# A change to a kernel

A Trainium2 kernel in raw Bass for eight cores. Each change is traced through the code before it is run; then its result is given, and at the end why.

## The inputs

From the reference program:

~~~python
D_MODEL = 2048
BATCH = 8
SEQ = 2048
DEPTH = 2
DEC_BATCH = 8
DEC_SEQ = 16
PAST_LEN = 2048
CHUNK = 64
EPS = 1e-6
A_WIDTH = 1024
A_GROUPS = 4
A_GROUP_DIM = A_WIDTH // A_GROUPS
A_CHUNK = 128
B_HEADS = 16
B_Q_RANK = 512
B_KV_RANK = 512
B_NOPE = 128
B_ROPE = 64
B_VDIM = 128
B_QK = B_NOPE + B_ROPE
B_WIDTH = B_HEADS * B_VDIM
ATTN_SCALE = B_QK ** -0.5
ROPE_BASE = 10000.0
Q_BLOCK = 128
C_WIDTH = 1024
C_CONV = 3
N_BRANCH = 3
IN_SIZES = (A_WIDTH, A_WIDTH, A_WIDTH,
            B_Q_RANK, B_KV_RANK, B_ROPE, B_WIDTH,
            C_WIDTH, C_WIDTH, C_WIDTH, C_WIDTH,
            N_BRANCH * D_MODEL)
IN_SPLITS = tuple(sum(IN_SIZES[:i + 1]) for i in range(len(IN_SIZES) - 1))
N_IN = sum(IN_SIZES)
kernel_name = 'hybrid_chunk_streaming_encoder_step'
def setup_inputs(seed: int = 0) -> dict:
    key = jax.random.key(seed)
    ks = jax.random.split(key, 24)
    def nrm(k, shape, scale):
        return jax.random.normal(k, shape, jnp.float32) * scale
    def gain(k, shape):
        return 1.0 + 0.05 * jax.random.normal(k, shape, jnp.float32)
    return {
        'x_prompt': nrm(ks[0], (BATCH, SEQ, D_MODEL), 1.0),
        'x_sample': nrm(ks[1], (DEC_BATCH, DEC_SEQ, D_MODEL), 1.0),
        'cache_ckv': nrm(ks[2], (DEPTH, DEC_BATCH, PAST_LEN, B_KV_RANK), 1.0),
        'cache_kpe': nrm(ks[3], (DEPTH, DEC_BATCH, PAST_LEN, B_ROPE), 1.0),
        'state_conv': nrm(ks[4], (DEPTH, DEC_BATCH, C_CONV - 1, C_WIDTH), 1.0),
        'norm_gain': gain(ks[5], (DEPTH, D_MODEL)),
        'w_in': nrm(ks[6], (DEPTH, D_MODEL, N_IN), D_MODEL ** -0.5),
        'a_v_gain': gain(ks[7], (DEPTH, A_WIDTH)),
        'a_ws': nrm(ks[8], (DEPTH, A_GROUPS, A_CHUNK, A_CHUNK), A_CHUNK ** -0.5),
        'a_bias': 1.0 + 0.1 * jax.random.normal(ks[9], (DEPTH, A_GROUPS, A_CHUNK), jnp.float32),
        'b_q_gain': gain(ks[10], (DEPTH, B_Q_RANK)),
        'b_w_qb': nrm(ks[11], (DEPTH, B_Q_RANK, B_HEADS * B_QK), B_Q_RANK ** -0.5),
        'b_kv_gain': gain(ks[12], (DEPTH, B_KV_RANK)),
        'b_kr_gain': gain(ks[13], (DEPTH, B_ROPE)),
        'b_w_kvb': nrm(ks[14], (DEPTH, B_KV_RANK, B_HEADS * (B_NOPE + B_VDIM)), B_KV_RANK ** -0.5),
        'b_qn_gain': gain(ks[15], (DEPTH, B_NOPE)),
        'b_qr_gain': gain(ks[16], (DEPTH, B_ROPE)),
        'b_kn_gain': gain(ks[17], (DEPTH, B_NOPE)),
        'c_conv_w': nrm(ks[18], (DEPTH, C_CONV, C_WIDTH), C_CONV ** -0.5),
        'w_pa': nrm(ks[19], (DEPTH, A_WIDTH, D_MODEL), A_WIDTH ** -0.5),
        'w_pb': nrm(ks[20], (DEPTH, B_WIDTH, D_MODEL), B_WIDTH ** -0.5),
        'w_pc': nrm(ks[21], (DEPTH, C_WIDTH, D_MODEL), C_WIDTH ** -0.5),
        'w_out': nrm(ks[22], (DEPTH, D_MODEL, D_MODEL), D_MODEL ** -0.5),
    }
~~~

## The kernel

This version passes the check below. Parts that the changes do not touch are left out, as marked.

~~~python
import bisect
import collections
import numpy as np
import concourse.bass as bass
import concourse.mybir as mybir
from concourse.bass_utils import run_bass_kernel_spmd
F32 = mybir.dt.float32
BF16 = mybir.dt.bfloat16
AF = mybir.ActivationFunctionType
ALU = mybir.AluOpType
D = 2048
EPS = 1e-6
SCALE = 192 ** -0.5
TS = [1040, 1024]
CHS = [[(0, 352), (352, 344), (696, 344)], [(0, 512), (512, 512)]]
C_AU, C_AV, C_AZ, C_CQ, C_CKV, C_KPE, C_BZ = 0, 1024, 2048, 3072, 3584, 4096, 4160
C_CH, C_CB, C_CC, C_CZ, C_G = 6208, 7232, 8256, 9280, 10304
NSLOT = 8
# ... lines 19 to 31 left out
BLOCKS = block_names()
BIDX = {b: i for i, b in enumerate(BLOCKS)}
# ... lines 34 to 84 left out
class Sched:
# ... lines 86 to 104 left out
        self.mode = None
# ... lines 106 to 139 left out
    def deps(self, E, st, reads, writes, rk=(), wk=(), extra=()):
        need = {}
        def add(kv, kind):
            k, v = kv
            if (k == E and E == 'pe') or (k, v) == st:
                return
            if need.get(k, 0) < v:
                need[k] = v
# ... lines 148 to 151 left out
            elif ap.tensor.name.startswith('ps'):
# ... lines 153 to 162 left out
            elif ap.tensor.name.startswith('ps'):
# ... lines 164 to 170 left out
        for k in rk:
            b = self.dram.setdefault(k, [None, {}])
            if b[0]:
                add(b[0], 'raw')
            b[1][st[0]] = max(b[1].get(st[0], 0), st[1])
        for k in wk:
            b = self.dram.setdefault(k, [None, {}])
            if b[0]:
                add(b[0], 'waw')
            for kv in b[1].items():
                add(kv, 'war')
            self.dram[k] = [st, {}]
        for kv in extra:
            add(kv, 'raw')
        at = 0.0
# ... lines 186 to 192 left out
    def op(self, E, fn, reads, writes, inc=True, hold=0.3, lag=0.1, mode=None):
        st = (E, self.cnt[E] + 1)
        at = max(self.t[E], self.deps(E, st, reads, writes))
        if mode is not None:
# ... lines 197 to 207 left out
    def dma(self, Q, out, in_, key, rk=(), wk=(), slow=False, us=None):
        if key not in self.dkeys:
            name = 'd%d' % len(self.dkeys)
            self.dkeys[key] = name
            self.sem[name] = self.nc.alloc_semaphore(name)
        name = self.dkeys[key]
        c = self.dcount.get(name, 0)
        st = (name, c + 16)
        at = self.deps(Q, st, [in_], [out], rk, wk, [(name, c)] if c else [])
        if us is not None:
            self.t[Q] = max(self.t[Q], at) + 0.1
            self.fin[st] = self.t[Q] + us
        self.dcount[name] = c + 16
        if self.dry:
            return
        kw = dict(allow_slow_non_contiguous=True) if slow else {}
        self.E[Q].dma_start(out=out, in_=in_, **kw).then_inc(self.sem[name], 16)
# ... lines 225 to 229 left out
class Fifo:
    def __init__(self, tiles):
        self.free_ = collections.deque(tiles)
    def get(self):
        assert self.free_, 'pool is empty'
# ... lines 235 to 239 left out
        self.S, self.ps = S, ps
# ... lines 241 to 244 left out
        return sorted(self.S.bank_ready(self.ps[b]) for b in self.free_)[n - 1] if n else 0.0
# ... lines 246 to 254 left out
        self.banks, self.reads, self.writes, self.pools, self.cond, self.after = banks, reads, writes, pools, cond, after
class Layout:
    pass
def allocate(nc):
    L = Layout()
    L.base = {}
    end = nc.sbuf_usable_end
    start = (nc.sbuf_base + 31) // 32 * 32
    class Region:
        def __init__(self, lo, hi):
            self.at, self.hi = lo, hi
        def tile(self, name, shape, dt, at=None):
            n = mybir.dt.size(dt)
            for s in shape[1:]:
                n *= s
            off = self.at if at is None else at
            t = nc.alloc_sbuf_tensor_at(name, list(shape), dt, offset=off)
            L.base[t.name] = off
            if at is None:
                self.at = (off + n + 31) // 32 * 32
                assert self.at <= self.hi, (name, self.at, self.hi)
            return t
    A = Region(start, end)
    RB = 16 * 1040 * 2
    R0 = A.at
    L.R = [A.tile('R%d' % i, [128, 16, 1040], BF16) for i in range(3)]
    L.Rf = [A.tile('R%df' % i, [128, 8, 1040], F32, at=R0 + i * RB) for i in range(3)]
    L.yc = A.tile('yc', [128, 8, 1040], BF16)
    ya_at = A.at
    L.ya = A.tile('ya', [128, 8, 1040], BF16)
    L.W = [A.tile('W%d' % i, [128, 2048], BF16) for i in range(NSLOT)]
    kp_at = A.at
    L.kp = [A.tile('kp%d' % i, [128, 2064], BF16) for i in range(2)]
# ... lines 288 to 294 stand in the diff
        setattr(L, name, A.tile(name, shape, dt))
    scr = A.at
    x_at = (end - 3 * 8320) // 32 * 32
    def region_set(parity):
        return [Region(scr, end), Region(ya_at, ya_at + RB // 2), Region(R0 + (1 - parity) * RB + RB // 2, R0 + (2 - parity) * RB)]
    def place(regs, items):
        out = {}
        for name, shape, dt in items:
            n = mybir.dt.size(dt)
            for s in shape[1:]:
                n *= s
            for r in regs:
                if r.at + n <= r.hi:
                    out[name] = r.tile(name, shape, dt)
                    break
            else:
                raise AssertionError(('no room', name, [r.hi - r.at for r in regs]))
        return out
    def setof(name, count, shape, dt):
        return [('%s%d' % (name, i), shape, dt) for i in range(count)]
    L.B = []
    L.S = []
    L.P3 = []
    for p in range(4):
        par, t0 = p % 2, p < 2
        items = [('tabC', [128, 1040], F32), ('tabS', [128, 1040], F32)] + setof('F', 6, [128, 512], F32) + [('tabK', [128, 1040], F32)]
# ... lines 321 to 330 left out
        d = place(regs, items)
        k_at = L.base[d['tabK'].name]
        d.update(place([Region(k_at, k_at + 4160)] + regs, setof('P', 7 if t0 else 6, [128, 512], BF16)))
        L.B.append(d)
        L.S.append(None)
        if t0:
# ... lines 337 to 339 left out
            for r in region_set(par):
                at = r.at
                for lo, t in busy:
                    if r.at <= lo < r.hi:
                        regs.append(Region(at, lo))
# ... lines 345 to 348 left out
                regs.append(Region(at, r.hi))
# ... lines 350 to 352 left out
            L.S[-1] = place(regs, items)
        h_at = R0 + (1 - par) * RB
        d = {'vn': Region(h_at, h_at + RB).tile('vn', [128, 9, 1024], BF16)}
        free = [Region(h_at + 18432, h_at + RB), Region(scr, x_at)]
        d.update(place(free, [('avg', [128, 1024], F32), ('ssv', [128, 16], F32), ('junk', [128, 256], BF16)] + setof('avs', 2, [16, 256], F32)
                       + [('Sa', [128, 1024], BF16)] + setof('sl', 4, [128, 520], BF16) + setof('ct', 5, [128, 520], F32)))
        L.P3.append(d)
    L.P4 = place([Region(scr, x_at)], [('Sa', [128, 1024], BF16)] + setof('sg', 3, [128, 1040], BF16) + setof('ct', 5, [128, 520], F32))
    L.P4.update(place([Region(kp_at, kp_at + 8320)], setof('acc', 2, [128, 1040], F32)))
    L.X = place([Region(x_at, end)], setof('xs', 3, [128, 8, 520], BF16))
    L.PN = []
    for d in L.B:
        at = L.base[d['vcur0'].name]
        assert at >= scr + 12480 and at == L.base[L.B[0]['vcur0'].name] and L.base[d['vcur1'].name] == at + 4096
        L.PN.append(place([Region(at, at + 8192)], [('accx', [128, 1040], F32)] + setof('rsx', 1, [128, 512], F32)))
# ... lines 368 to 374 stand in the diff
    def din(name, shape):
        return nc.dram_tensor(name, list(shape), F32, kind="ExternalInput").ap()
    def dout(name, shape):
        return nc.dram_tensor(name, list(shape), F32, kind="ExternalOutput").ap()
    xt = [din("x0", [16, 128, 1040]), din("x1", [16, 128, 1024])]
    wst = din("wst", [2, len(BLOCKS), 128, 2048])
# ... lines 381 to 384 left out
    cwc_d = din("cwc_d", [128, 2, 3, 8]); wsT_d = din("wsT_d", [2, 128, 4, 128]); bias_d = din("bias_d", [2, 1, 512]); avg_d = din("avg_d", [2, 1024])
# ... lines 386 to 395 left out
    L = allocate(nc)
    ps = [nc.alloc_psum_tensor("ps%d" % i, [128, 512], F32) for i in range(8)]
    S = Sched(nc, L.base)
    def emit(plan):
        S.reset()
        S.dry = plan is None
        order = []
        def mm(out, lhsT, rhs, start, stop, inc=None, skip=False):
            n = 1
            for d in out.shape[1:]:
                n *= d
            mode = (1 if lhsT.shape[0] <= 64 else 0, 1 if out.shape[0] <= 64 else 0)
            hold = max(n / 2400, 0.11) * (4 if lhsT.dtype == F32 else 1)
            if mode[1] and not start and lhsT.shape[0] == 128:
                hold = 0.01
            S.op('pe', lambda e: e.matmul(out, lhsT=lhsT, rhs=rhs, start=start, stop=stop, skip_group_check=skip), [lhsT, rhs], [out],
                 stop if inc is None else inc, hold, 0.2, mode)
# ... lines 413 to 417 left out
        def act(out, in_, func, bias=None, scale=1.0, accum=None):
            kw = {}
            r = [in_]
            if bias is not None:
# ... lines 422 to 425 left out
            if accum is not None:
                kw['accum_out'] = accum
            S.op('act', lambda e: e.activation(out=out, in_=in_, func=func, scale=scale, **kw), r, [out] + ([accum] if accum is not None else []),
                 hold=0.06 + size(in_) / 1200, lag=0.12)
        def tt(out, a, b, op, eng='dve'):
            S.op(eng, lambda e: e.tensor_tensor(out=out, in0=a, in1=b, op=op), [a, b], [out], hold=0.1 + size(a) / (960 if eng == 'dve' else 300), lag=0.06)
# ... lines 432 to 434 left out
        def ts(out, a, s1, s2, op0, op1, eng='dve'):
            S.op(eng, lambda e: e.tensor_scalar(out=out, in0=a, scalar1=s1, scalar2=s2, op0=op0, op1=op1),
                 [a] + [s for s in (s1, s2) if not isinstance(s, float)], [out], hold=0.16 + size(a) / 960, lag=0.06)
        def tsm(out, a, s, eng='dve'):
            ts(out, a, s, 1.0, ALU.mult, ALU.mult, eng)
        def rsq(t, eps):
            ts(t, t, eps, 1.0, ALU.add, ALU.mult, 'pool')
            p, n = t.shape
            tt(t, t, L.nhalf[0:p, 0:n], ALU.pow, 'pool')
        def cp(out, a, eng='dve'):
            S.op(eng, lambda e: e.tensor_copy(out=out, in_=a), [a], [out], hold=0.1 + size(a) / 960, lag=0.06)
        def memset(ap, v, eng='dve'):
            S.op(eng, lambda e: e.memset(ap, v), [], [ap])
        W = Layout()
        W.live = {}
# ... lines 450 to 456 stand in the diff
                s = W.free.popleft()
                W.loaded[key] = s
# ... lines 459 to 465 stand in the diff
                    W.live[key] = 0
                    order.append(key)
                return L.W[0]
            assert key in W.loaded, ('no slot for', key, W.loaded)
            return L.W[W.loaded[key]]
        def done(key):
            if plan is None:
                return
            W.free.append(W.loaded.pop(key))
            w_issue()
# ... lines 476 to 489 left out
        def when(w):
            if w.cond is not None and not w.cond():
# ... lines 492 to 496 left out
            if t is None:
                return None
            if w.after is not None:
# ... lines 500 to 518 left out
        def run(order_, filler=None, reserve=0):
            while True:
# ... lines 521 to 525 left out
                for i, (w, fn) in enumerate(fins):
                    t = when(w)
                    if t is not None and (best is None or t < best[0]):
                        best = (t, i, None)
                    if t is not None and t + HOP <= now:
                        break
                if not (best and best[0] + HOP <= now):
                    for st in streams:
# ... lines 534 to 536 left out
                        if t is not None and (best is None or t < best[0]):
                            best = (t, None, st)
                        if t is not None and t + HOP <= now:
                            break
                    if filler is not None and not filler[0].over and filler[1]() > reserve and not (best and best[0] + HOP <= now):
                        t = when(filler[0].want)
                        if t is not None and (best is None or t < best[0]):
                            best = (t, None, filler[0])
                if best is None:
                    assert not fins and all(st.over for st in streams), 'no step can start'
                    return
                if best[1] is not None:
                    fins.pop(best[1])[1]()
                else:
                    best[2].step()
        def group(out, K, lhs, rhs, step=True):
            for k in range(K):
# ... lines 554 to 561 stand in the diff
        memset(L.ones[:, :], 1.0)
        memset(L.onesf[:, :], 1.0)
        memset(L.ones0[:, :], 0.0)
        memset(L.ones0[:, 0:32], 1.0)
        memset(L.avg32[:, :], 1.0 / 32)
        memset(L.mean128[:, :], 1.0 / 128)
        memset(L.mean64[:, :], 0.0)
        memset(L.mean64[0:64, 0:64], 1.0 / 64)
        memset(L.mean64[64:128, 64:128], 1.0 / 64)
# ... lines 571 to 579 stand in the diff
            return lambda n: (a[:, n] if n < 8 else L.Rf[2][:, n - 8])
        sqp = Fifo([L.P5['sqf0'], L.P5['sqf1']])
# ... lines 582 to 590 stand in the diff
                act(q[:, 0:w], x, AF.Square)
                tt(acc, acc, q[:, 0:w], ALU.add, eng)
                sqp.put(q)
        def xnorm(p, l, c0, w):
# ... lines 595 to 601 stand in the diff
            G.put(b)
            for k in range(16):
                stt(xn[:, k, c0:c0 + w], X(k)[:, c0:c0 + w], L.ngc[:, l, k:k + 1], r[:, 0:w], ALU.mult, ALU.mult)
            XN[p] += 1
        def load_x(ti, p):
            for i in range(2):
                a = L.Rf[1 - p % 2] if i == 0 else L.Rf[2]
                for c0, w in CHS[ti]:
                    S.dma('sp', a[:, :, c0:c0 + w], xt[ti][8 * i:8 * i + 8, :, c0:c0 + w].rearrange("n p t -> p n t"), ('xl', i, c0))
        def run_pass(p, ti, l, nxt):
            T = TS[ti]
            CH = CHS[ti]
# ... lines 614 to 629 left out
            def wb(b):
                return (l, p, b)
            def wv(b, n):
                return need(wb(b))[:, :].rearrange("p (k n) -> p k n", n=n)
            def xr_(c0, w):
                return lambda k: xn[:, k, c0:c0 + w]
# ... lines 636 to 652 stand in the diff
                    for j in range(4):
                        yield Want(2, reads=[xn[:, :, c0:c0 + w]], pools=[(Fp, 3)], cond=lambda: XN[p] > ci)
                        v = wv((which, j), 128)
                        b = G.get()
                        bs.append(b)
                        group(ps[b][:, 0:w], 16, lambda k: v[:, k, :], xr_(c0, w), step=False)
                        if c0 + w == T:
                            done(wb((which, j)))
                        if j == 0:
                            acc = Fp.get()
                            act(acc[:, 0:w], ps[b][:, 0:w], AF.Square)
                        else:
                            q = Fp.get()
                            act(q[:, 0:w], ps[b][:, 0:w], AF.Square)
                            tt(acc[:, 0:w], acc[:, 0:w], q[:, 0:w], ALU.add)
                            Fp.put(q)
                    def fin(c0=c0, w=w, bs=bs, acc=acc):
                        b = G.get()
                        mm(ps[b][:, 0:w], L.onesf[:, :], acc[:, 0:w], True, True)
                        Fp.put(acc)
# ... lines 673 to 675 left out
                        for j in range(4):
                            src = ps[bs[j]][:, 0:w]
                            if out is None:
                                stt(dst[:, j, c0:c0 + w], src, gain[:, l, j:j + 1], r[:, 0:w], ALU.mult, ALU.mult)
                            else:
                                o = Fp.get()
                                stt(o[:, 0:w], src, gain[:, l, j:j + 1], r[:, 0:w], ALU.mult, ALU.mult)
                                S.dma('sp', out[l, j, :, c0:c0 + w], o[:, 0:w], 'o_' + o.name, us=4)
# ... lines 684 to 688 left out
                    fins.append((Want(1, reads=[acc[:, 0:w]], pools=[(Fp, 1)], cond=lambda: XN[p] == nc_), fin))
            def kpe():
                for ci, (c0, w) in enumerate(CH):
# ... lines 692 to 697 left out
                    def fin(c0=c0, w=w, b=b, q=q):
                        b2 = G.get()
                        mm(ps[b2][0:64, 0:w], L.mean64f[0:64, :], q[0:64, 0:w], True, True)
# ... lines 701 to 704 left out
                        tt(q[0:64, 0:w], ps[b][0:64, 0:w], B['tabK'][0:64, c0:c0 + w], ALU.mult)
                        tt(u[0:64, 0:w], ps[b][64:128, 0:w], B['tabK'][64:128, c0:c0 + w], ALU.mult)
                        G.put(b)
                        tt(q[0:64, 0:w], q[0:64, 0:w], u[0:64, 0:w], ALU.add)
                        tt(u[0:64, 0:w], q[0:64, 0:w], r[0:64, 0:w], ALU.mult)
                        S.dma('sp', o_kpe[ti][l, :, c0:c0 + w], u[0:64, 0:w], 'o_' + u.name, us=4)
                        n = min(c0 + w, 1024) - c0
                        for lo, a, m in ((kbase + c0, 0, n), (2048, n, w - n)):
                            if m > 0:
                                act(L.kp[0][0:64, lo:lo + m], u[0:64, a:a + m], AF.Copy)
                                act(L.kp[1][64:128, lo:lo + m], u[0:64, a:a + m], AF.Copy)
# ... lines 716 to 719 left out
                        if t0 and c0 + w == T:
                            S.dma('sp', kpsc[l], L.kp[0][0:64, 0:1024], 'kp0', wk=[('kp', l)], us=4)
# ... lines 722 to 727 left out
            def headnorm(b, w, meanm, gain, out, then):
# ... lines 729 to 731 left out
                tsm(f[:, 0:w], ps[b][:, 0:w], gain)
                G.put(b)
                def fin():
                    b2 = G.get()
                    mm(ps[b2][:, 0:w], meanm, q[:, 0:w], True, True)
# ... lines 737 to 740 left out
                    tt(out, f[:, 0:w], r[:, 0:w], ALU.mult)
# ... lines 742 to 745 left out
            def pre_v(pr):
                vt = B['vcur%d' % (pr % 2)]
                ok = lambda: N['ckv'] == nc_ and N['pv'] >= 2 * pr - 2
                for s2 in range(4):
                    yield Want(2, reads=[ckT[:, :, s2 * 256:s2 * 256 + 256]], cond=ok)
                    if s2 == 0 and not t0:
                        S.dma('sp', B['vpast%d' % (pr % 2)][:, :, :].rearrange("p s d -> p (s d)"), Vsc[l, pr], 'vl%d' % (pr % 2), rk=[('V', l, pr)], us=5)
# ... lines 753 to 758 left out
                    if s2 % 2:
                        cp(o, ps[b][:, :])
# ... lines 761 to 764 left out
                    if s2 == 3 and t0:
                        S.dma('sp', Vsc[l, pr], vt[:, :, :].rearrange("p s d -> p (s d)"), 'vs%d' % (pr % 2), wk=[('V', l, pr)], us=5)
# ... lines 767 to 883 left out
            def pv():
# ... lines 885 to 893 left out
                for _ in range(natt):
# ... lines 895 to 903 left out
                    if first:
                        mm(ps[d][:, :], L.ones0[:, :], pt[:, :], True, False, inc=True, skip=True)
# ... lines 906 to 911 left out
                    if last:
                        hi, lo = HL.get()
                        cp(hi[:, :], ps[d][:, :])
                        tt(lo[:, :], ps[d][:, :], hi[:, :], ALU.subtract)
# ... lines 916 to 918 left out
                        def fin(h=h, q0=q0, hi=hi, lo=lo, o=o):
                            b = G.get()
                            mm(ps[b][:, :], L.avg32[:, :], hi[:, :], True, False)
                            mm(ps[b][:, :], L.avg32[:, :], lo[:, :], False, True)
# ... lines 923 to 927 left out
                            tt(yb[:, h, q0:q0 + 512], ps[o][:, :], r[:, :], ALU.mult)
# ... lines 929 to 933 left out
            def conv(c):
                hc, tf = B['hc%d' % (c % 2)], B['tf']
                parts = [(2, 0, 512), (514, 512, 512)] + ([(1028, 1024, 16)] if t0 else [])
                for a, o, w in parts:
                    bg.append((c, lambda a=a, w=w: tsm(tf[:, 0:w], hc[:, a:a + w], L.cwc[:, l, 2, c:c + 1])))
                    bg.append((c, lambda a=a, w=w: stt(tf[:, 0:w], hc[:, a - 1:a - 1 + w], L.cwc[:, l, 1, c:c + 1], tf[:, 0:w], ALU.mult, ALU.add)))
                    bg.append((c, lambda a=a, o=o, w=w: stt(yc[:, c, o:o + w], hc[:, a - 2:a - 2 + w], L.cwc[:, l, 0, c:c + 1], tf[:, 0:w], ALU.mult, ALU.add)))
                def states():
                    cp(L.cst[:, l, c, :], hc[:, 1024:1026])
                    cp(L.cst32[:, c, :], hc[:, 1042:1044] if t0 else hc[:, 1024:1026])
                    if c == 7:
                        S.dma('sp', o_conv[1 if t0 else 0, l], L.cst32[:, :, :], 'cst32', us=4)
                bg.append((c, states))
            def branch_c():
                for c in range(8):
# ... lines 949 to 958 left out
                    if t0:
                        memset(hc[:, 0:2], 0.0)
                        cp(hc[:, 1026:1028], L.scv[:, l, c, :])
                    else:
                        cp(hc[:, 0:2], L.cst[:, l, c, :])
                    for c0, w in CH:
# ... lines 965 to 969 left out
                        tt(hc[:, 2 + c0:2 + c0 + n], ps[b][:, 0:n], B['chs'][:, c0:c0 + n], ALU.mult)
                        if n < w:
                            tt(hc[:, 1028:1044], ps[b][:, n:w], B['chs'][:, 1024:1040], ALU.mult)
# ... lines 973 to 976 left out
                    for c0, w in CH:
# ... lines 978 to 982 left out
                        tt(yc[:, c, c0:c0 + w], ps[b][:, 0:w], yc[:, c, c0:c0 + w], ALU.mult)
# ... lines 984 to 994 left out
            Q = L.P3[p]
            H = T // 2
            subs = [(0, 260), (260, 260)] if t0 else [(0, 512)]
            fq = collections.deque()
            def fill(n):
                for _ in range(min(n, len(fq))):
                    fq.popleft()()
            def drain():
                while fq:
                    fq.popleft()()
            ready = set()
            def prep(key, Z):
                y = ('sum',) + key
                def half(i):
                    def fn():
                        x0, x1 = need(wb(key + (0,))), need(wb(key + (1,)))
                        o = 1024 * i
                        tt(need(wb(y))[:, o:o + 1024], x1[:, o:o + 1024], x0[:, 1024 - o:2048 - o], ALU.add)
                    return fn
                def diff():
                    x0, x1 = need(wb(key + (0,))), need(wb(key + (1,)))
                    tt(x1[:, :], x1[:, :], x0[:, :], ALU.subtract)
                def both():
# ... lines 1018 to 1024 stand in the diff
                return [lambda: tt(x6, b11, b12, ALU.add), lambda: tt(x7, b21, b22, ALU.add), lambda: tt(x1, b11, b22, ALU.add),
                        lambda: tt(d21, b21, b11, ALU.subtract), lambda: tt(d12, b12, b22, ALU.subtract)]
            def quad(key, Z, CT, x, xs, use, nxt_):
                if key not in ready:
                    drain()
# ... lines 1030 to 1033 left out
                def prod(bs, lhs, rhs, first):
                    for b, (s, w) in zip(bs, subs):
                        for k in range(8):
                            mm(ps[b][:, 0:w], lhs(k), rhs(k, s, w), first and k == 0, k == 7, skip=not first)
                def part(out, a, b, op):
                    for i, (s, w) in enumerate(subs):
                        tt(out[:, s:s + w], ps[a[i]][:, 0:w], b[:, s:s + w], op)
                def copy(bs):
                    t = CT.get()
                    for b, (s, w) in zip(bs, subs):
                        act(t[:, s:s + w], ps[b][:, 0:w], AF.Copy)
                        G.put(b)
                    return t
                def banks():
                    return [G.get() for _ in subs]
# ... lines 1049 to 1054 stand in the diff
                c = banks()
# ... lines 1056 to 1073 stand in the diff
                part(t, z, t1, ALU.subtract)
                use(0, 1, t)
                fill(1)
                prod(q, lambda k: x1[:, 0, k, :], lambda k, s, w: xs[2][:, k, s:s + w], False)
                part(t1, q, t1, ALU.add)
                give(q)
                use(0, 0, t1)
                fill(1)
                prod(z, lambda k: x1[:, 1, k, :], lambda k, s, w: xs[1][:, k, s:s + w], False)
                done(wb(key + (1,)))
# ... lines 1084 to 1096 stand in the diff
            S.dma('sp', Q['avg'][:, :], avg_d[l].partition_broadcast(128), 'avg')
            tsm(Q['avg'][:, :], Q['avg'][:, :], 16.0)
            vn = Q['vn']
            for g in range(4):
                vv = [wv(('av', g, i), 256) for i in range(2)]
                banks_ = []
                ss = Q['ssv']
                tiles = [(s, s * 128, 128) for s in range(8)] + ([(8, 1024, 16)] if t0 else [])
                for s, a, m in tiles:
# ... lines 1106 to 1110 left out
                    if s % 2 == 1 or s == 8:
# ... lines 1112 to 1114 left out
                        fill(1)
                for i in range(2):
                    done(wb(('av', g, i)))
                if g == 3:
                    drain()
# ... lines 1120 to 1124 left out
                for s, a, m in tiles:
                    src = ps[banks_[s // 2]][0:m, (s % 2) * 256:(s % 2) * 256 + 256]
                    gn = Q['avg'][0:m, g * 256:(g + 1) * 256]
                    if s < 8:
                        stt(vn[0:m, s, g * 256:(g + 1) * 256], src, ss[0:m, s:s + 1], gn, ALU.mult, ALU.mult)
                    else:
                        o = Q['avs%d' % (g % 2)]
                        stt(o[:, :], src, ss[0:m, s:s + 1], gn, ALU.mult, ALU.mult)
                        S.dma('sp', o_av[l, :, g * 256:(g + 1) * 256], o[:, :], 'avs%d' % (g % 2))
                        cp(vn[0:m, 8, g * 256:(g + 1) * 256], o[:, :])
# ... lines 1135 to 1138 left out
            def gated(dst, m):
                def use(i, h, t):
# ... lines 1141 to 1144 left out
                    def fn():
                        tt(o, o, s[:, 0:H], ALU.mult)
                        SL.put(s)
                    fq.append(fn)
# ... lines 1149 to 1154 left out
            def use_au(m):
                def use(i, h, t):
                    o = ya[:, 2 * m + i, h * H:h * H + H]
                    def fn():
                        tt(o, t[:, 0:H], o, ALU.mult)
                        CT.put(t)
                    fq.append(fn)
                return use
            for key in zs:
                w, m = key
                use = gated(yc, m) if w == 'cz' else gated(yb, m) if w == 'bz' else use_az(m) if w == 'az' else use_au(m)
                quad(key, Q, CT, xn, xs, use, after[key])
            drain()
            for c in range(8):
# ... lines 1169 to 1175 stand in the diff
                        mm(ps[b][:, i * 128:(i + 1) * 128], vn[:, s, c * 128:(c + 1) * 128], L.wsmT[:, l, g, :], False, i == 3)
                    tick()
                    tt(ya[:, c, half * 512:half * 512 + 512], ps[b][:, :], ya[:, c, half * 512:half * 512 + 512], ALU.mult)
# ... lines 1179 to 1185 stand in the diff
            SG = Fifo([L.P4['sg%d' % i] for i in range(3)])
            CT = Fifo([L.P4['ct%d' % i] for i in range(5)])
            acc = [L.P4['acc%d' % i] for i in range(2)]
            for m in range(8):
                for k, K, wn, y in ((0, 8, 'pa', ya), (2, 8, 'pc', yc), (1, 16, 'pb', yb)):
# ... lines 1191 to 1195 left out
                    for i in range(2):
# ... lines 1197 to 1200 left out
                        for c0, w in CH:
                            b = G.get()
                            group(ps[b][:, 0:w], K, lambda q: w_[:, q, :], lambda q: y[:, q, c0:c0 + w])
                            o = acc[i][:, c0:c0 + w]
                            if k == 0:
                                tt(o, ps[b][:, 0:w], sg[i][:, c0:c0 + w], ALU.mult)
                                G.put(b)
                            else:
                                t = CT.get()
                                tt(t[:, 0:w], ps[b][:, 0:w], sg[i][:, c0:c0 + w], ALU.mult)
                                G.put(b)
                                tt(o if k == 2 else hT[:, 2 * m + i, c0:c0 + w], o, t[:, 0:w], ALU.add)
                                CT.put(t)
                            fill(1)
# ... lines 1215 to 1221 left out
            src = xt[ti] if l == 0 else xmid[ti]
            inq = []
            def load_r(n):
                t = XR.get()
                S.dma('sp', t[:, 0:T], src[n], 'r_' + t.name, rk=[('xm', ti, n)])
# ... lines 1227 to 1232 left out
            for fn in reversed(hmix[3:5]):
                fq.appendleft(fn)
# ... lines 1235 to 1237 left out
            if l == 1 and nxt:
                load_x(nti, p + 1)
            X = xf(p + 1)
            def store(n, t):
                if l == 0:
                    S.dma('sp', xmid[ti][n], X(n)[:, 0:T], ('xs', n % 4), wk=[('xm', ti, n)])
                else:
                    S.dma('sp', yo[ti][n], t[:, 0:T], 'y_' + t.name)
                XR.put(t)
            def outproj(n, u, c0, w, t, eng):
                if l == 0:
                    tt(X(n)[:, c0:c0 + w], u, t[:, c0:c0 + w], ALU.add)
                    stat(p + 1, X(n)[:, c0:c0 + w], n, c0, w, eng)
                else:
                    tt(t[:, c0:c0 + w], u, t[:, c0:c0 + w], ALU.add)
            def use_wo(m, xr2, eng):
                def use(i, h, t):
                    def fn():
                        outproj(2 * m + i, t[:, 0:H], h * H, H, xr2[i], eng)
                        CT.put(t)
                    fq.append(fn)
                return use
            for m in range(6):
# ... lines 1261 to 1264 left out
                drain()
                if l == 1 and nxt:
                    for n in (2 * m, 2 * m + 1):
                        for c0, w in CHS[nti]:
                            stat(p + 1, X(n)[:, c0:c0 + w], n, c0, w, 'pool')
# ... lines 1270 to 1274 left out
            if l == 1 and nxt:
                for n in last:
                    for c0, w in CHS[nti]:
                        stat(p + 1, X(n)[:, c0:c0 + w], n, c0, w, 'dve')
            vs = {n: wv(('wn', n), 128) for n in last}
            tl = {n: inq.pop(0) for n in last}
            todo = list(CHS[nti]) if nxt else []
            for ci, (c0, w) in enumerate(CH):
# ... lines 1283 to 1287 left out
                while todo and todo[0][0] + todo[0][1] <= c0 + w:
# ... lines 1289 to 1291 left out
                    else:
                        fins.append((Want(1, reads=[L.PN[p + 1]['accx'][:, a:a + z]]), lambda a=a, z=z: xnorm(p + 1, nl, a, z)))
# ... lines 1294 to 1296 left out
        def sweep_load(p, l, c4):
            i = c4 % 2
            Z = L.B[p] if i == 0 else L.S[p]
            S.dma('pool', Z['ctm%d' % i][:, :, :], ctm_d[l, :, c4 * 4:c4 * 4 + 4, :], 'ctm%d' % i)
            S.dma('pool', Z['cfm%d' % i][:, :, :], cfm_d[l, :, :, c4 * 512:c4 * 512 + 512], 'cfm%d' % i)
            S.dma('pool', Z['kpc%d' % i][0:64, :], kpc_d[l, :, c4 * 512:c4 * 512 + 512], 'kpc%d' % i)
        def sample_sweep(p, l, ckT, yb, wb, wv):
            B = L.B[p]
            Z = dict(L.S[p])
# ... lines 1306 to 1312 left out
            for h in range(16):
# ... lines 1314 to 1316 left out
                for k in range(4):
                    mm(ps[qb[k // 2]][:, (k % 2) * 256 + h * 16:(k % 2) * 256 + h * 16 + 16], v[:, h % 4, k * 128:(k + 1) * 128], B['qsn'][:, h, :],
# ... lines 1319 to 1321 left out
            for i in range(2):
                cp(Z['qab'][:, 2 * i:2 * i + 2, :].rearrange("p k t -> p (k t)"), ps[qb[i]][:, :])
# ... lines 1324 to 1327 left out
            for k in range(4):
                o = pt[0:16, k * 128:(k + 1) * 128]
                S.op('pe', lambda e: e.transpose(out=o, in_=ckT[:, k, 1024:1040], identity=L.ident[:, :]), [ckT[:, k, 1024:1040], L.ident[:, :]], [o])
            cp(Z['ctn'][:, :], pt[0:16, 0:512])
            G.put(b)
            NT = 17
            def tilev(i):
# ... lines 1335 to 1338 left out
                return (16, lambda k: ckT[:, k, 1024:1040], L.kp[0][:, 2048:2064], lambda k: Z['ctn'][:, k * 128:(k + 1) * 128])
# ... lines 1340 to 1356 left out
            def scores(i):
                m, cf, kp, _ = tilev(i)
# ... lines 1359 to 1361 left out
                for k in range(4):
                    mm(ps[b][0:m, 0:256], cf(k), Z['qab'][:, k, :], k == 0, k == 3, inc=False, skip=True)
                mm(ps[b][0:m, 256:512], kp, B['qsp'][:, :, :].rearrange("p h t -> p (h t)"), False, True, skip=True)
                t = Z['tS%d' % (i % 2)]
                stt(t[0:m, :].rearrange("p (h t) -> p h t", t=16), ps[b][0:m, 0:256].rearrange("p (h t) -> p h t", t=16), float(128 ** 0.5),
                    ss[0:m, :].unsqueeze(2).to_broadcast([m, 16, 16]), ALU.mult, ALU.mult)
                tt(t[0:m, :], ps[b][0:m, 256:512], t[0:m, :], ALU.add)
                G.put(b)
                act(Z['PS%d' % (i % 3)][0:m, :], t[0:m, :], AF.Exp, scale=SCALE)
            def context(i):
# ... lines 1372 to 1374 left out
                for k in range(4):
                    mm(ps[cb[k // 2]][:, (k % 2) * 256:(k % 2) * 256 + 256], ct(k), pr, i == 0 and k % 2 == 0, i == NT - 1, inc=i == NT - 1, skip=True)
                mm(ps[db][:, 0:256], L.ones[0:m, :], pr, i == 0, i == NT - 1, inc=True, skip=True)
# ... lines 1378 to 1393 left out
            for k in range(4):
                tt(Z['ctxn'][:, k, :], ps[cb[k // 2]][:, (k % 2) * 256:(k % 2) * 256 + 256], r[:, :], ALU.mult)
# ... lines 1396 to 1399 left out
            for h in range(16):
                v = wv(('vv', h // 4), 512)
                o = (h % 4) * 128
                for k in range(4):
                    mm(ps[b][:, h * 16:h * 16 + 16], v[:, k, o:o + 128], Z['ctxn'][:, k, h * 16:h * 16 + 16], h == 0 and k == 0, k == 3,
                       skip=True)
                if h % 4 == 3:
# ... lines 1407 to 1430 stand in the diff
            S.finish('sp')
        return order
    with nc.Block() as block:
        @block.sync
        def _(sync_eng):
# ... lines 1436 to 1439 left out
def _tables():
    half = 32
    inv = (np.float32(10000.0) ** (-np.arange(half, dtype=np.float32) / np.float32(half))).astype(np.float32)
    C = np.zeros((2, 128, 1040), np.float32)
    Sn = np.zeros((2, 128, 1040), np.float32)
    K = np.zeros((2, 128, 1040), np.float32)
    for t in range(2):
        pos = np.concatenate([t * 1024 + np.arange(1024), 2048 + np.arange(16)]).astype(np.float32)
        ang = (pos[:, None] * inv[None, :]).astype(np.float32)
        c, s = np.cos(ang).astype(np.float32).T, np.sin(ang).astype(np.float32).T
# ... lines 1450 to 1454 left out
def _pack(w_in, w_qb, w_kvb, w_pa, w_pb, w_pc, w_out):
# ... lines 1456 to 1464 left out
    for l in range(2):
        qb = w_qb[l].reshape(512, 16, 192)
        kvb = w_kvb[l].reshape(512, 16, 256)
        for b in BLOCKS:
# ... lines 1469 to 1502 left out
            out[l, BIDX[b]] = rows(w)
    return out
def kernel(x_prompt, x_sample, cache_ckv, cache_kpe, state_conv,
# ... lines 1506 to 1519 left out
    shared = dict(
        wst=_pack(f(w_in), f(b_w_qb), f(b_w_kvb), f(w_pa), f(w_pb), f(w_pc), f(w_out)),
        ngc_d=col(norm_gain, 16), kvg_d=col(b_kv_gain, 4), qg_d=col(b_q_gain, 4), qng_d=f(f(b_qn_gain).T), kng_d=f(f(b_kn_gain).T),
        qrc_d=f(np.stack([np.concatenate([qr, qr], 1).T, np.concatenate([qsw, qsw], 1).T], axis=2)),
        krc_d=f(np.concatenate([kr, ksw], 1).T),
        cwc_d=f(f(c_conv_w).reshape(2, 3, 8, 128).transpose(3, 0, 1, 2)),
        wsT_d=f(f(a_ws).transpose(0, 3, 1, 2)), bias_d=f(a_bias).reshape(2, 1, 512), avg_d=f(a_v_gain), rC=C, rS=Sn, rK=K)
# ... lines 1527 to 1529 left out
    for b in range(8):
        m = dict(shared)
        m['x0'] = f(np.concatenate([xp[b, 0:1024], xs[b]], axis=0).T.reshape(16, 128, 1040))
        m['x1'] = f(xp[b, 1024:2048].T.reshape(16, 128, 1024))
# ... lines 1534 to 1538 left out
    R = run_bass_kernel_spmd(nc, maps, core_ids=list(range(8))).results
    g = lambda b, n: np.asarray(R[b][n], dtype=np.float32)
    yp, ys, kvp, kvs, pep, pes, cvp, cvs, av = [], [], [], [], [], [], [], [], []
    for b in range(8):
        y0, y1 = g(b, 'y0').reshape(2048, 1040).T, g(b, 'y1').reshape(2048, 1024).T
# ... lines 1544 to 1557 left out
~~~

## The check

Each version is built for the chip and then run in the instruction-level simulator with its race detector on. The run must end, and the outputs must be finite and agree with the reference within bounds. A version can fail by a data race, a semaphore race, a deadlock, NaN or inf, wrong values, a read of memory that it has not written, or a refusal by the build. The simulator fills memory that was never written with NaN and refuses most reads of bytes that still belong to an earlier tile. The race detector takes semaphore waits and drains, with what follows from them, as order. Queue order serves between TensorE's matmuls and transposes, except in the row-tile case below; on another engine it does not order a compute instruction's write after an earlier compute instruction's read, whatever the distance. It also counts as data races, when nothing orders them, two engines on one PSUM bank and 32-partition quadrant, reads included; two matmuls from different row tiles of one tiling mode into one bank and quadrant; and two Pool instructions in which different Q7 cores both read or both write the same 16 partitions, the cores being counted from each operand's start partition. A wait on an engine's compute instruction covers its earlier compute instructions. Most reads of SBUF or PSUM bytes last written under another tensor's name are refused, padding included.

## Change 1, to the kernel above

~~~diff
--- before.py
+++ after.py
@@ -288,7 +288,7 @@
     A.at = kp_at + 8320
     for name, shape, dt in (('ones', [128, 128], BF16), ('ones0', [128, 128], BF16), ('avg32', [128, 128], BF16), ('mean128', [128, 128], BF16), ('mean64', [128, 128], BF16), ('onesf', [128, 128], F32),
                             ('mean64f', [128, 64], F32),
-                            ('ident', [128, 128], BF16), ('wsmT', [128, 2, 4, 128], BF16), ('biasr', [128, 512], BF16), ('cst', [128, 2, 8, 2], BF16),
+                            ('ident', [128, 128], BF16), ('wsmT', [128, 2, 4, 128], BF16), ('biasr', [128, 2, 512], BF16), ('cst', [128, 2, 8, 2], BF16),
                             ('cst32', [128, 8, 2], F32), ('ngc', [128, 2, 16], F32), ('kvgc', [128, 2, 4], F32), ('qgc', [128, 2, 4], F32),
                             ('qngc', [128, 2], F32), ('kngc', [128, 2], F32), ('qrc', [128, 2, 2], F32), ('krc', [128, 2], F32),
                             ('cwc', [128, 2, 3, 8], F32), ('epsc', [128, 1], F32), ('nhalf', [128, 16], F32), ('scv', [128, 2, 8, 2], BF16)):
@@ -368,7 +368,7 @@
     L.P5 = place([Region(scr, at), Region(at + 8192, end)], setof('xr', 4, [128, 1040], F32) + setof('sqf', 2, [128, 520], F32) + [('Sa', [128, 1024], BF16)]
                  + setof('ct', 4, [128, 520], F32))
     L.H = place([Region(L.base[L.yc.name], ya_at + RB // 2), Region(kp_at, kp_at + 8320)], setof('hs', 5, [128, 8, 520], BF16))
-    L.C0 = place([Region(scr, end)], [('iot', [128, 128], F32), ('tril', [128, 128], F32), ('wsr', [128, 4, 128], F32), ('b32', [64, 512], F32)])
+    L.C0 = place([Region(scr, end)], [('iot', [128, 128], F32), ('tril', [128, 128], F32), ('wsr0', [128, 4, 128], F32), ('wsr1', [128, 4, 128], F32), ('b32', [64, 2, 512], F32), ('accy', [128, 1040], F32)])
     return L
 def build():
     nc = bass.Bass("TRN2", target_bir_lowering=False, dynamic_dma_scratch_size=4096)
@@ -450,7 +450,7 @@
         W.free = collections.deque(range(NSLOT))
         W.next = 0
         W.loaded = {}
-        def w_issue():
+        def w_issue(rk=()):
             while plan is not None and W.free and W.next < len(plan):
                 key = plan[W.next]
                 W.next += 1
@@ -459,7 +459,7 @@
                 l, b = key[0], key[2]
                 if b[0] == 'sum':
                     continue
-                S.dma('pool', L.W[s][:, :], wst[l, BIDX[b]], 'W%d' % s)
+                S.dma('pool', L.W[s][:, :], wst[l, BIDX[b]], 'W%d' % s, rk=rk)
         def need(key):
             if plan is None:
                 if key not in W.live:
@@ -554,8 +554,13 @@
                 mm(out, lhs(k), rhs(k), k == 0, k == K - 1)
             if step:
                 tick()
-        w_issue()
         C0 = L.C0
+        for i, a in ((0, L.Rf[1]), (1, L.Rf[2])):
+            for j in (0, 4):
+                S.dma('sp', a[:, j:j + 4, 0:352], xt[0][8 * i + j:8 * i + j + 4, :, 0:352].rearrange("n p t -> p n t"), ('xo', i, j), wk=[('open', i, j)])
+        for c0, w in CHS[0][1:]:
+            for i, a in ((0, L.Rf[1]), (1, L.Rf[2])):
+                S.dma('sp', a[:, :, c0:c0 + w], xt[0][8 * i:8 * i + 8, :, c0:c0 + w].rearrange("n p t -> p n t"), ('xl', i, c0))
         S.op('pool', lambda e: e.iota(C0['iot'][:, :], [[1, 128]], base=0, channel_multiplier=-1, allow_small_or_imprecise_dtypes=True), [], [C0['iot'][:, :]])
         S.op('dve', lambda e: e.tensor_single_scalar(out=L.ident[:, :], in_=C0['iot'][:, :], scalar=0.0, op=ALU.is_equal), [C0['iot'][:, :]], [L.ident[:, :]])
         S.op('dve', lambda e: e.tensor_single_scalar(out=C0['tril'][:, :], in_=C0['iot'][:, :], scalar=0.0, op=ALU.is_ge), [C0['iot'][:, :]], [C0['tril'][:, :]])
@@ -571,9 +576,14 @@
         memset(L.mean64f[:, :], 1.0 / 64)
         memset(L.epsc[:, :], EPS)
         memset(L.nhalf[:, :], -0.5)
-        memset(L.biasr[:, :], 0.0)
+        memset(L.biasr[:, :, :], 0.0)
         for t, d in ((L.ngc, ngc_d), (L.kvgc, kvg_d), (L.qgc, qg_d), (L.qngc, qng_d), (L.kngc, kng_d), (L.qrc, qrc_d), (L.krc, krc_d), (L.cwc, cwc_d)):
-            S.dma('sp', t.ap() if hasattr(t, 'ap') and callable(t.ap) else t[:], d, 'c_' + t.name)
+            S.dma('act', t.ap() if hasattr(t, 'ap') and callable(t.ap) else t[:], d, 'c_' + t.name)
+        w_issue([('open', i, j) for i in range(2) for j in (0, 4)])
+        for l in range(2):
+            S.dma('sp', C0['wsr%d' % l][:, :, :], wsT_d[l], 'wsr%d' % l)
+            for r in (0, 32):
+                S.dma('sp', C0['b32'][r:r + 1, l, :], bias_d[l], 'b32%d%d' % (l, r))
         S.dma('pool', L.scv[:], scv_d, 'c_scv')
         def xf(p):
             a = L.Rf[1 - p % 2]
@@ -582,9 +592,10 @@
         XN = collections.Counter()
         begun = set()
         def stat(p, x, n, c0, w, eng='dve'):
-            acc = L.PN[p]['accx'][:, c0:c0 + w]
-            if n < 2 and (p, c0) not in begun:
-                begun.add((p, c0))
+            two = p == 0 and eng == 'pool'
+            acc = (C0['accy'] if two else L.PN[p]['accx'])[:, c0:c0 + w]
+            if n < 2 and (p, c0, two) not in begun:
+                begun.add((p, c0, two))
                 act(acc, x, AF.Square)
             else:
                 q = sqp.get()
@@ -595,7 +606,9 @@
             X = xf(p)
             xn = L.R[p % 2]
             b = G.get()
-            mm(ps[b][:, 0:w], L.onesf[:, :], L.PN[p]['accx'][:, c0:c0 + w], True, True)
+            if p == 0:
+                mm(ps[b][:, 0:w], L.onesf[:, :], C0['accy'][:, c0:c0 + w], True, False)
+            mm(ps[b][:, 0:w], L.onesf[:, :], L.PN[p]['accx'][:, c0:c0 + w], p != 0, True)
             r = L.PN[p]['rsx0']
             act(r[:, 0:w], ps[b][:, 0:w], AF.Ln, bias=L.epsc[:, 0:1], scale=1.0 / D)
             act(r[:, 0:w], r[:, 0:w], AF.Exp, scale=-0.5)
@@ -636,17 +649,17 @@
             def rsqrt(r, src, scale, eps):
                 act(r, src, AF.Ln, bias=eps, scale=scale)
                 act(r, r, AF.Exp, scale=-0.5)
-            memset(L.kp[0][64:128, :], 0.0)
-            memset(L.kp[1][0:64, :], 0.0)
+            memset(L.kp[0][64:128, :], 0.0, 'pool')
+            memset(L.kp[1][0:64, :], 0.0, 'pool')
             S.dma('sp', B['tabK'][:, 0:T], rK[ti, :, 0:T], 'tabK', us=4)
             S.dma('sp', B['tabC'][:, 0:T], rC[ti, :, 0:T], 'tabC', us=4)
             S.dma('sp', B['tabS'][:, 0:T], rS[ti, :, 0:T], 'tabS', us=4)
             if not t0:
                 S.dma('sp', L.kp[0][0:64, 0:1024], kpsc[l], 'kp0', rk=[('kp', l)], us=4)
                 S.dma('sp', L.kp[1][64:128, 0:1024], kpsc[l], 'kp1', rk=[('kp', l)], us=4)
-            tsm(B['tabK'][:, 0:T], B['tabK'][:, 0:T], L.krc[:, l:l + 1])
-            tsm(B['tabC'][:, 0:T], B['tabC'][:, 0:T], L.qrc[:, l, 0:1])
-            tsm(B['tabS'][:, 0:T], B['tabS'][:, 0:T], L.qrc[:, l, 1:2])
+            tsm(B['tabK'][:, 0:T], B['tabK'][:, 0:T], L.krc[:, l:l + 1], 'pool')
+            tsm(B['tabC'][:, 0:T], B['tabC'][:, 0:T], L.qrc[:, l, 0:1], 'pool')
+            tsm(B['tabS'][:, 0:T], B['tabS'][:, 0:T], L.qrc[:, l, 1:2], 'pool')
             def latent(which, gain, dst, out):
                 for ci, (c0, w) in enumerate(CH):
                     bs = []
@@ -1018,7 +1031,7 @@
                     x0 = need(wb(key + (0,)))
                     tt(Z['Sa'][:, :], x0[:, 0:1024], x0[:, 1024:2048], ALU.add)
                     ready.add(key)
-                fq.extend([half(0), half(1), diff, both])
+                return [half(0), half(1), diff, both]
             def mixes(x, xs):
                 b11, b12, b21, b22 = x[:, 0:8, 0:H], x[:, 0:8, H:T], x[:, 8:16, 0:H], x[:, 8:16, H:T]
                 x1, x6, x7, d21, d12 = xs
@@ -1049,6 +1062,8 @@
                 def give(bs):
                     for b in bs:
                         G.put(b)
+                ahead = prep(*nxt_) if nxt_ is not None else []
+                fq.extend(ahead[0:3])
                 a = banks()
                 prod(a, lambda k: y[:, 0, k, :], lambda k, s, w: x[:, 8 + k, H + s:H + s + w], True)
                 t1 = copy(a)
@@ -1056,18 +1071,17 @@
                 prod(c, lambda k: y[:, 1, k, :], lambda k, s, w: x[:, k, s:s + w], True)
                 done(wb(('sum',) + key))
                 t2 = copy(c)
+                drain()
                 z = banks()
                 prod(z, lambda k: sa[:, k, :], lambda k, s, w: xs[0][:, k, s:s + w], True)
                 part(t1, z, t1, ALU.subtract)
-                if nxt_ is not None:
-                    prep(*nxt_)
-                fill(3)
+                fq.extend(ahead[3:])
+                fill(1)
                 q = banks()
                 prod(q, lambda k: x0[:, 0, k, :], lambda k, s, w: xs[3][:, k, s:s + w], True)
                 t = CT.get()
                 part(t, q, t2, ALU.add)
                 use(1, 0, t)
-                fill(1)
                 prod(z, lambda k: x0[:, 1, k, :], lambda k, s, w: xs[4][:, k, s:s + w], False)
                 done(wb(key + (0,)))
                 t = CT.get()
@@ -1084,13 +1098,12 @@
                 part(t2, z, t2, ALU.subtract)
                 give(z)
                 use(1, 1, t2)
-                fill(2)
             zs = [(w, m) for w, n in (('cz', 4), ('bz', 8), ('az', 4), ('au', 4)) for m in range(n)]
             gs = [('g', k, m) for m in range(8) for k in (0, 2, 1)]
             ws = [('wo', m) for m in range(6)]
             seq = [(k, L.P3[p]) for k in zs] + [(k, L.P4) for k in gs] + [(k, L.P5) for k in ws]
             after = {seq[i][0]: (seq[i + 1] if i + 1 < len(seq) else None) for i in range(len(seq))}
-            prep(*seq[0])
+            fq.extend(prep(*seq[0]))
             xs = [L.X['xs%d' % i][:, :, 0:H] for i in range(3)] + [xn[:, 8:16, 0:H], xn[:, 0:8, H:T]]
             mix = mixes(xn, xs)
             fq.extend(mix[0:3])
@@ -1169,7 +1182,7 @@
                 g = c // 2
                 for half in range(2):
                     b = G.get()
-                    rb = L.biasr[:, g * 128:(g + 1) * 128].unsqueeze(1).to_broadcast([128, 4, 128])
+                    rb = L.biasr[:, l, g * 128:(g + 1) * 128].unsqueeze(1).to_broadcast([128, 4, 128])
                     mm(ps[b][:, :].rearrange("p (s t) -> p s t", t=128), L.ones[:, :], rb, True, False)
                     for i in range(4):
                         s = half * 4 + i
@@ -1179,7 +1192,7 @@
                     G.put(b)
                 if t0:
                     b = G.get()
-                    mm(ps[b][:, 0:16], L.ones[:, :], L.biasr[:, g * 128:g * 128 + 16], True, False)
+                    mm(ps[b][:, 0:16], L.ones[:, :], L.biasr[:, l, g * 128:g * 128 + 16], True, False)
                     mm(ps[b][:, 0:16], vn[0:16, 8, c * 128:(c + 1) * 128], L.wsmT[0:16, l, g, 0:16], False, True)
                     tt(ya[:, c, 1024:1040], ps[b][:, 0:16], ya[:, c, 1024:1040], ALU.mult)
                     G.put(b)
@@ -1407,24 +1420,20 @@
                     done(wb(('vv', h // 4)))
             cp(yb[:, :, 1024:1040], ps[b][:, 0:256].rearrange("p (h t) -> p h t", t=16))
             G.put(b)
-        load_x(0, 0)
         passes = [(0, 0), (0, 1), (1, 0), (1, 1)]
         X0 = xf(0)
         for c0, w in CHS[0]:
             for n in range(16):
-                stat(0, X0(n)[:, c0:c0 + w], n, c0, w)
+                stat(0, X0(n)[:, c0:c0 + w], n, c0, w, 'pool' if n % 2 else 'dve')
             xnorm(0, 0, c0, w)
+        b32 = C0['b32']
         for l in range(2):
-            S.dma('sp', C0['wsr'][:, :, :], wsT_d[l], 'wsr')
             for g in range(4):
-                tt(L.wsmT[:, l, g, :], C0['wsr'][:, g, :], C0['tril'][:, :], ALU.mult)
+                tt(L.wsmT[:, l, g, :], C0['wsr%d' % l][:, g, :], C0['tril'][:, :], ALU.mult, 'pool')
+        cp(L.biasr[0:1, :, :], b32[0:1, :, :], 'pool')
+        cp(L.biasr[32:33, :, :], b32[32:33, :, :], 'pool')
+        tt(L.biasr[32:33, :, :], b32[32:33, :, :], L.biasr[32:33, :, :], ALU.subtract, 'pool')
         for p, (ti, l) in enumerate(passes):
-            b32 = C0['b32']
-            S.dma('sp', b32[0:1, :], bias_d[l], 'b32a')
-            S.dma('sp', b32[32:33, :], bias_d[l], 'b32b')
-            cp(L.biasr[0:1, :], b32[0:1, :])
-            cp(L.biasr[32:33, :], b32[32:33, :])
-            tt(L.biasr[32:33, :], b32[32:33, :], L.biasr[32:33, :], ALU.subtract)
             run_pass(p, ti, l, passes[p + 1] if p + 1 < 4 else None)
         flush()
         if not S.dry:
~~~

### Trace

1. Hunks in order.
- a. `biasr` grows to [128,2,512] bf16, +1024 B; `scr` moves up 1024 B.
- b. `C0`: `wsr0`, `wsr1`, `b32` [64,2,512], new `accy` [128,1040] F32, all in `Region(scr, end)`.
- c, d. `w_issue(rk)` passes `rk` to the Pool weight DMAs.
- e. The x0 load moves to the top, keys `('xo',i,j)`, `('xl',i,c0)`, `wk=('open',i,j)`.
- f. Constants load from the `act` queue; `w_issue` waits on `open`; `wsr*`, `b32` loaded once.
- g. `stat`: pass 0 with `eng='pool'` accumulates into `accy`.
- h. `xnorm`: two matmuls into one bank for p == 0.
- i. `kp` memsets and three table `tsm` move to Pool.
- j to m. `prep` returns its list; `quad` queues it earlier, adds `drain()`, drops two `fill`.
- n, o. `biasr` is indexed by `l`.
- p. Odd n go to Pool; `wsmT` products and `biasr` set-up go to Pool, once.

2. Does C0 fit, and what does it overlap? Offsets from `scr`: `iot` 0, `tril` 512, `wsr0` 1024, `wsr1` 3072, `b32` 5120 (4096 B), `accy` 9216 (4160 B), ending at 13376. `Region(scr, end)` holds at least the 3 x 8320 B of `L.X`, so C0 fits. `accx` sits at `at = L.base[d['vcur0'].name]` with `assert at >= scr + 12480`. The constant 12480 is 3 x 4160: `tabC`, `tabS` and, after six `F` tiles, `tabK`. In item order the first region takes `tabC` 0 to 4160, `tabS` to 8320, six `F` of 2048 B to 20608, `tabK` to 24768, and `vcur0` comes among the later items. With first-fit placement `at` is then 24768 or more past `scr`, above 13376. `accy` and `accx` are disjoint on that order; the rest of the item list is left out.

3. Does `accy` share bytes with `sqf0`/`sqf1`? P5 is placed in `[Region(scr, at), Region(at + 8192, end)]`: four `xr` of 4160 B, then two `sqf` of 2080 B. With `at - scr` at least 24768, `xr0..3` take 0 to 16640, `sqf0` 16640 to 18720, `sqf1` to 20800. `accy` ends at 13376, so of these tiles it overlaps only `xr2` and `xr3`, which `load_r` first writes late in pass 0. The overlap is harmless in time.

4. `stat` for p = 0, c0 = 0. n=0, dve: `two` False, key (0,0,False) begun, `act(acc, x, Square)` writes `accx[:,0:352]`. n=1, pool: `two` True, key (0,0,True) begun, writes `accy[:,0:352]`. n=2: ACT writes `q`, DVE adds into `accx`. n=3: Pool adds into `accy`. n=15: Pool, `accy`. The same holds for c0 = 352 and 696. Both accumulators are written before their first read. For p+1 >= 1, `two` is False and the key acts as before.

5. Pool adds `tt(acc, acc, q, add, 'pool')`: all operands are SBUF, start at partition 0, 128 partitions, so each Q7 core reads and writes its own 16 partitions. Same-engine order: `add` drops a dependency on an earlier instruction only when `k == E and E == 'pe'`, so Pool after Pool gets a semaphore wait.

6. `xnorm`, p = 0: `mm(..., accy, True, False)` then `mm(..., accx, False, True)` on `ps[b][:,0:w]`. The Trainium skill, PSUM, states that a first-flagged matmul clears the written bits and overwrites, and that a later unflagged one accumulates where bits are set. The sum covers all 16 squares. The first has `inc` False with stamp `(pe, cnt+1)`, which the second matmul's increment meets; that covers later overwrites of `accy`.

7. x0 load: four DMAs cover `[:, j:j+4, 0:352]` of `Rf[1]` (n 0 to 7) and `Rf[2]` (n 8 to 15); the others cover 352:696 and 696:1040. `xf(0)` gives `Rf[1]` and `Rf[2]`, matching. Keys: the `xo` keys add four semaphores, `wsr`/`b32` go from 3 to 6, so 7 more; the total cannot be formed here. The Pool weight DMAs wait on the four `xo` semaphores at 16; these SP DMAs wait on nothing, so no cycle arises.

8. C0 lifetime: `tabC` (0 to 4160) and `tabS` (4160 to 8320) overwrite `tril`, `wsr*`, `b32` in pass 0. Their last reads, the Pool `wsmT` products and the `biasr` copies and subtract, are emitted before `run_pass`, and the DMA passes `[out]` to `deps`. The address bookkeeping is left out, but `L.base` is given to `Sched` for it. Removing the per-pass `b32` DMAs removes no wait that other code needs; `biasr` now persists with both layers.

9. Pool `biasr` set-up. `cp(biasr[0:1], b32[0:1])` and `cp(biasr[32:33], b32[32:33])` are consecutive. Counted from each operand's start partition, both run on core 0, yet they touch partitions 0 and 32, different 16-partition groups. The `tt` on row 32 is again core 0 on partition 32. Rows 0 and 32 of `b32` are written for both `l` before the reads. No clash within these three.

10. Is `biasr` row 32 in conflict with another Pool instruction? `memset(L.biasr...)` is on DVE. A full-128 Pool instruction serves partitions 32 to 47 with core 2, and `b32[32:33]` is read by core 0. The rule on different cores reading or writing the same 16 partitions then needs a closer look. `cp(biasr[32:33])` follows the last `wsmT` product, which reads `wsr1` and `tril` on all 128 partitions and writes `wsmT` on all 128. No data dependency joins them: the copy waits on the `b32` DMA and the DVE memset only. Core 2 of the product reads partitions 32 to 47, core 0 of the copy reads partition 32.

11. The same pattern with memsets. `memset(L.kp[0][64:128,:], 0.0, 'pool')` starts at 64: cores 0 to 3 write partitions 64 to 127. The preceding `wsmT` products write partitions 64 to 127 with cores 4 to 7. The following `tsm(tabK, ..., 'pool')` also writes 64 to 127 with cores 4 to 7. Waits: the memset has no reads and depends only on earlier users of `kp[0]` bytes; `tsm(tabK)` waits on its DMA and `krc`. The `tabK` DMA (offset 20608) lies beyond C0, so C0's tiles bring it no Pool wait. The Trainium skill, GPSIMD Engine Reference, warns that consecutive Pool instructions are no barrier between cores. The check states its rule by 16 partitions, with no condition on bytes. Nothing printed orders the memset at partition 64 with `tsm(tabK)`, so two different cores write the same 16 partitions unordered. The middle of `deps` is left out; the printed part has no cross-core edge.

12. `quad` reorder. `ahead[0:3]` read the next key's x0, x1 and write its `sum` slot; `drain()` comes after `done(('sum',)+key)`, so live slots are x0, x1 of this key plus three of the next, 5 of 8. `both` writes `Sa`; it is queued after `prod(z, sa...)` and run by `fill(1)` with an empty queue, so the matmul reads precede it in emission. `both` reads x0 only, and `diff` alters x1 after both halves. CT pool: the four `use` closures are released by two fills and the next `drain()`; P5 has four `ct`. The `CT` size for `wo` and lines 1261 to 1264 partly decide this; `drain()` follows each `wo` quad, and `gated` is partly left out. With five tiles: t1, t2 of the last quad may be pending while `copy(a)`, `copy(c)` take two, 4 of 5.

13. Weighing. Space, values and initial writes close in steps 2 to 8 and 12. The open finding is steps 10 and 11: Pool instructions starting at partition 32 or 64 next to full-width Pool instructions, with no semaphore between. It arises at set-up and in pass 0 on every schedule. The forecast is a data race under the Pool core rule.

Verdict before the run: it fails with a data race (chance of passing: 35 in 100).

### Result

The version failed with a data race.

~~~text
RaceCondition: Serialization hazard (Pool instruction with Q7 core 0 writing SBUF partitions 32-47 then Pool instruction with Q7 core 2 writing SBUF partitions 32-47): the earlier instruction is Pool instruction #46 and engine Pool is only synchronized with Pool instructions through #45 when the current instruction issues; two Q7 cores both reading, or both writing, the same 16 SBUF partitions at the same time can corrupt data and hang the Pool engine (seen on trn2 hardware). Make the Pool engine wait for the earlier instruction's completion before it issues the current one.
Earlier instruction:
I-802 :  PL TensorTensor out=[dt.bfloat16@biasr_70_set+32768:[[1024, 1], [1, 1024]]] in=[dt.float32@b32_386_set+32768:[[1024, 1], [1, 1024]], dt.bfloat16@biasr_70_set+32768:[[1024, 1], [1, 1024]]] op=AluOpType.subtract  update:S[pg_pool]++1
Current instruction:
I-804 :  PL Memset out=[dt.bfloat16@kp1_60_set:[[2064, 64], [1, 2064]]] mode=Const constant=0  update:S[pg_pool]++1
~~~

## Trying a fix

Steps 10 and 11 found it: I-802, Pool #46, is the `tt` on `biasr[32:33]` (core 0, partition 32); I-804 clears `kp[1][0:64]`, core 2 writing 32-47, with Pool synchronized only through #45. Pool operands must start at partition 0; `kp[0][64:128]` slips likewise.

~~~diff
--- before.py
+++ after.py
@@ -650,5 +650,5 @@
                 act(r, src, AF.Ln, bias=eps, scale=scale)
                 act(r, r, AF.Exp, scale=-0.5)
-            memset(L.kp[0][64:128, :], 0.0, 'pool')
+            memset(L.kp[0][64:128, :], 0.0)
             memset(L.kp[1][0:64, :], 0.0, 'pool')
             S.dma('sp', B['tabK'][:, 0:T], rK[ti, :, 0:T], 'tabK', us=4)
@@ -1432,6 +1432,6 @@
                 tt(L.wsmT[:, l, g, :], C0['wsr%d' % l][:, g, :], C0['tril'][:, :], ALU.mult, 'pool')
         cp(L.biasr[0:1, :, :], b32[0:1, :, :], 'pool')
-        cp(L.biasr[32:33, :, :], b32[32:33, :, :], 'pool')
-        tt(L.biasr[32:33, :, :], b32[32:33, :, :], L.biasr[32:33, :, :], ALU.subtract, 'pool')
+        cp(L.biasr[32:33, :, :], b32[32:33, :, :])
+        tt(L.biasr[32:33, :, :], b32[32:33, :, :], L.biasr[32:33, :, :], ALU.subtract)
         for p, (ti, l) in enumerate(passes):
             run_pass(p, ti, l, passes[p + 1] if p + 1 < 4 else None)
~~~

The three instructions that start at partition 32 or 64 go to the Vector engine, as before the change. The printed Pool compute instructions then start at partition 0, so each core keeps its own 16 partitions. No space or semaphore is added. The remaining risks are a left-out Pool instruction with another start partition, or a fault later in the reordered `quad` that this early race hid. Chance of passing: 76 in 100.

The patched version passed the check.

The run confirms that the reported pair is gone; it was not run on a chip. The patch cures the fault: the partition-32 and partition-64 starts leave Pool. Moving the `kp[0]` memset was not tested alone. It gives up Pool for three instructions; the row 0 copy and the `kp[1]` memset stay there. "Pool operands must start at partition 0" is too strong: another start is allowed where no different core reads or writes the same 16 partitions at the same time, or with a wait on the earlier instruction. The message names that wait as the mend; it was not tried here.

## Why change 1 failed

The check's rule decides: two Pool instructions in which different Q7 cores both read or both write the same 16 partitions need a wait, cores being counted from each operand's start partition. The tiles differ, so the printed lines of `deps` give no wait. Before the change all of these lines ran on DVE.

The message says that such a pair can corrupt data and hang Pool on trn2. The Trainium skill, GPSIMD Engine Reference, says that consecutive Pool instructions are no barrier between cores.

The trace in hindsight. Steps 10 and 11 decided it: the Pool core rule, applied to operands starting at partition 32 or 64. The reported pair was not named. Step 10's pair, `wsmT` product then `cp(biasr[32:33])`, comes earlier in emission and was not the one reported; what ordered it is not printed. Because the detector passed that pair, step 10 is shown false where it says that the copy waits on the `b32` DMA and the DVE memset only, and so is step 13 where it counts that pair as having no semaphore between. Step 11's pair, `kp[0][64:128]` against `tsm(tabK)`, was not run alone; the patched version does not have it. Steps 2 and 3 rested on left-out item lists, steps 8, 11 and 12 on left-out lines. The patched version keeps the layout, the load order and `quad` as changed, which settles the space, overlap and `quad` doubts in the simulator.

To carry over. When instructions move to Pool, list each operand's start partition, and wherever different cores of two Pool instructions both read or both write the same 16 partitions, look for a wait between the two, even if they work on different tiles. A dependency tracker that goes by bytes adds no wait for such a pair itself where the two share no bytes.
